# A change to a kernel

A Trainium2 kernel in Tile for eight cores. Each change is traced through the code before it is run; then its result is given, and at the end why.

## The inputs

From the reference program:

~~~python
D_MODEL = 1024
BATCH = 1
SEQ = 512
DEPTH = 1
N_META = 16
FOURIER_GROUPS = 4
FOURIER_GROUP_DIM = 128
FOURIER_WIDTH = FOURIER_GROUPS * FOURIER_GROUP_DIM
CONV_HEADS = 8
CONV_HEAD_DIM = 64
CONV_WIDTH = CONV_HEADS * CONV_HEAD_DIM
CONV_TAPS = 3
N_BRANCHES = 2
D_FF = 2816
RMS_EPS = 1e-6
IN_COLS = FOURIER_WIDTH + 3 * CONV_WIDTH + N_BRANCHES * D_MODEL
DILATED_PATTERNS = ((128, 1), (512, 4), (2048, 16))
N_GROUPS = len(DILATED_PATTERNS)
HEADS_PER_GROUP = 4
N_HEADS_A = N_GROUPS * HEADS_PER_GROUP
HEAD_DIM = 128
QKV_WIDTH = N_HEADS_A * HEAD_DIM
ATTN_OUT = HEADS_PER_GROUP * HEAD_DIM
CONV_DIM = D_MODEL
CONV_WIDTH_2 = 31
FFN_CONV_WIDTH = 3
N_BUCKETS = 32
MAX_DISTANCE = 2048
IN_WIDTH = 3 * QKV_WIDTH + 2 * CONV_DIM + 2 * D_MODEL
LN_EPS = 1e-5
NEG_INF = -1e30
_drawn_inputs = setup_float32
def setup_float32(seed=0):
    out = dict(first_inputs(seed))
    for name, value in second_inputs(seed + 1).items():
        if name != "x":
            out[name + "_2"] = value
    return out
def setup_float32(seed=0):
    import zlib
    import numpy as np
    out = dict(_drawn_inputs(seed))
    spreads = {}
    factors = {'b_gates': 8.0,
     'conv_b_mix': 7.19,
     'g_mix_post': 3.018,
     'g_ffn_pre': 2.872,
     'conv_b_ffn': 5.981,
     'g_ffn_post': 14.79,
     'b_gate_2': 38.48,
     'conv_ln_b_2': 55.926,
     'ffn_conv_b_2': 23.197,
     'rel_bias_2': 3.258,
     'conv_dw_b_2': 31.187,
     'conv_ln_g_2': 23.206,
     'norm_mix_pre_2': 4.672,
     'norm_mix_post_2': 17.342,
     'norm_ffn_pre_2': 4.257,
     'norm_ffn_post_2': 19.8}
    for name, (base, spread) in spreads.items():
        noise = np.random.default_rng([zlib.crc32(name.encode()), seed]).standard_normal(out[name].shape)
        drawn = base * np.exp(spread * noise) if base else spread * noise
        out[name] = __import__('jax').numpy.asarray(drawn.astype(out[name].dtype))
    for name, factor in factors.items():
        out[name] = (out[name] * factor).astype(out[name].dtype)
    return out
def setup_inputs():
    return {k: jnp.asarray(v).astype(jnp.bfloat16) for k, v in setup_float32(0).items()}
~~~

## The kernel

This version passes the check below. Parts that the changes do not touch are left out, as marked.

~~~python
import numpy as np
import ml_dtypes
import concourse.bass as bass
from concourse import mybir
BF = mybir.dt.bfloat16
F32 = mybir.dt.float32
HF = mybir.dt.float16
ALU = mybir.AluOpType
ACTF = mybir.ActivationFunctionType
AX = mybir.AxisListType
ET = mybir.EngineType
D = 1024
L1 = 528
NEG = -1e30
GROUP = [list(range(8))]
def input_shard_spec():
    return {
        "w_down": (None, ("core_a", "core_b", "hbm"), None),
        "w_down_2": (None, ("core_a", "core_b", "hbm"), None),
    }
def _bf(a):
    return np.ascontiguousarray(np.asarray(a, np.float32)).astype(ml_dtypes.bfloat16)
def _dft_tables():
    c = np.arange(128)
    ang = 2 * np.pi * ((c[:, None] * c[None, :]) % 128) / 128
    feat = np.concatenate([np.cos(ang), np.sin(ang)], 1) / np.sqrt(128.0)
    t = np.arange(L1)
    seq = np.zeros((2, L1, 2, 264))
    for hf in range(2):
        tp = (15 + 64 * np.arange(8)[:, None] + 33 * hf + np.arange(33)[None, :]).reshape(-1)
        a = 2 * np.pi * ((t[:, None] * tp[None, :]) % L1) / L1
        seq[hf, :, 0] = np.cos(a) / np.sqrt(L1)
        seq[hf, :, 1] = -np.sin(a) / np.sqrt(L1)
    return feat.astype(np.float16), seq.reshape(2 * L1, 528).astype(np.float16)
def _bucket(dist):
    d = np.maximum(dist, 1).astype(np.float32)
    large = 16 + (np.log(d / np.float32(16)) / np.float32(np.log(2048 / 16)) * np.float32(16)).astype(np.int32)
    large = np.minimum(large, 31)
    return np.where(dist < 16, dist, large)
def _bias_tables():
    dist = 543 - np.arange(800)
    valid = dist >= 0
    b = _bucket(np.maximum(dist, 0))
    onehot = np.zeros((32, 800))
    onehot[b[valid], np.arange(800)[valid]] = 1.0
    mask = np.full((3, 800), NEG)
    mask[0][valid & (dist <= 128)] = 0.0
    mask[1][valid & (dist % 4 == 0)] = 0.0
    mask[2][valid & (dist % 16 == 0)] = 0.0
    return _bf(onehot), _bf(mask)
def kernel(tc, ins, outs):
    nc = tc.nc
    out = outs[0]
    pid = nc.partition_id()
    hf = pid % 2
    g4 = pid // 2
    feat_np, seq_np = _dft_tables()
    onehot_np, mask_np = _bias_tables()
    feat_d = nc.inline_tensor(feat_np, name="feat_tab")
# ... lines 60 to 63 left out
    bvec_d = nc.dram_tensor("bvec_scratch", [3, 768], BF)
    sb = tc.sbuf_pool(name="sb", bufs=1)
    psp = tc.psum_pool(name="ps", bufs=8)
    with sb as P, psp as PS, tc.manual_schedule(engines={ET.Activation, ET.Pool, ET.SP}):
        def T(shape, dt, name, tag=None):
            return P.tile(shape, dt, name=name, tag=tag or name)
        def bank(dt=F32):
            return PS.tile([128, 512 if dt == F32 else 1024], dt, name="bank", tag="bank")
        mm = nc.tensor.matmul
        V = nc.vector
        A = nc.scalar
        G = nc.gpsimd
        def bc(ap, shape):
            return ap.to_broadcast(shape)
        def after(dma, gate):
            tc.add_manual_dep(
                dma.ins, gate.ins.name,
                mybir.DependencyInfo(mybir.DependencyClass.Sync, mybir.DependencyReason.DATA),
                reason="keep prefetch behind the exchange",
            )
        tick = T([128, 8], F32, "tick")
        nticks = [0]
        def mark():
            i = nticks[0]
            nticks[0] += 1
            return G.memset(tick[:, i:i + 1], 0.0)
        def win(base, steps):
            return bass.AP(base.tensor, base.offset, [list(base.ap[0])] + [list(q) for q in steps])
        def r8(name):
            return ins[name][0].rearrange("(k p) -> k p", p=128)
        LNEXP = "natural_log_exp_and_others"
        A.preload_act_table_set(LNEXP)
        idf = T([128, 256], BF, "ident")
        ident = idf[:, 0:128]
# ... lines 98 to 102 left out
        V.memset(eps5[:], 1e-5)
        onesh = T([128, 128], HF, "onesh")
        V.memset(onesh[:], 1.0)
        onesf = T([128, 128], F32, "onesf")
        V.memset(onesf[:], 1.0)
        xt = T([128, 5, D], BF, "xt", "xt")
        x2 = ins["x"][0]
        vg = T([8, 128], BF, "vg")
        nc.scalar.dma_start(out=idf[:], in_=ident_d[:, :])
        nc.scalar.dma_start(out=vg[:], in_=r8("g_mix_pre"))
        nc.sync.dma_start(out=xt[0:16, 4, :], in_=ins["meta_tokens"][:, :])
        for i in range(4):
            nc.sync.dma_start(out=xt[:, i, :], in_=x2[128 * i:128 * i + 128, :])
        def wcols(t, src, off, n):
            return nc.sync.dma_start(
                out=t, in_=src[:, bass.ds(off, n)].rearrange("(k p) n -> p k n", p=128)
            )
        w1 = ins["w_in"][0]
        w1s = {}
        w1t = T([128, 8, 768], BF, "w1t", "w1t")
        w1s = {"u": w1t[:, :, 0:128], "c": w1t[:, :, 128:256], "v": w1t[:, :, 256:384], "b": w1t[:, :, 384:512],
               "g0": w1t[:, :, 512:640], "g1": w1t[:, :, 640:768]}
        feat = T([128, 256], HF, "feat")
        seq = T([128, 5, 2, 264], HF, "seq")
        wcols(w1s["u"], w1, g4 * 128, 128)
        wcols(w1s["c"], w1, g4 * 128 + 512, 128)
        v0 = T([6, 128], BF, "v0")
        for i in range(2):
            nc.scalar.dma_start(out=v0[i:i + 1, :], in_=ins["b_gates"][:, bass.ds(pid * 256 + 128 * i, 128)])
        nc.scalar.dma_start(out=v0[2:5, :], in_=ins["conv_w_mix"][0][:, bass.ds(g4 * 128, 128)])
        nc.scalar.dma_start(out=v0[5:6, :], in_=ins["conv_b_mix"][:, bass.ds(g4 * 128, 128)])
        nc.scalar.dma_start(out=feat[:], in_=feat_d[:, :])
        wcols(w1s["v"], w1, g4 * 128 + 1536, 128)
        wcols(w1s["b"], w1, g4 * 128 + 1024, 128)
        wcols(w1t[:, :, 512:768], w1, pid * 256 + 2048, 256)
        nc.sync.dma_start(
            out=seq[:, 0:4], in_=seq_d[bass.ds(hf * L1, 512), :].rearrange("(i p) (a t) -> p i a t", p=128, a=2)
        )
        nc.sync.dma_start(
            out=seq[0:16, 4], in_=seq_d[bass.ds(hf * L1 + 512, 16), :].rearrange("p (a t) -> p a t", a=2)
        )
        def wfull(src, kt, name, tag, parts=2):
            t = T([128, kt, D], BF, name, tag)
            w = D // parts
            for q in range(parts):
                d = nc.sync.dma_start(out=t[:, :, w * q:w * q + w], in_=src[:, w * q:w * q + w].rearrange("(k p) n -> p k n", p=128))
                if q == 0:
                    first = d
            return t, first
        def wup_load(src, name):
            t = T([128, 8, 2, 352], BF, name, "wup")
            for a in range(2):
                nc.sync.dma_start(
                    out=t[:, :, a, :],
                    in_=src[:, bass.ds(pid * 352 + 2816 * a, 352)].rearrange("(k p) n -> p k n", p=128),
                )
            return t
        def wdown_load(src, name):
            t = T([128, 3, D], BF, name, "wdown")
            d = nc.sync.dma_start(out=t[:, 0:2, :], in_=src[0:256, :].rearrange("(k p) n -> p k n", p=128))
            nc.sync.dma_start(out=t[0:96, 2, :], in_=src[256:352, :])
            return t, d
        wc, _ = wfull(ins["w_conv_out"][0], 4, "wc", "w4b")
        wf, _ = wfull(ins["w_fourier"][0], 4, "wf", "w4a")
        xo = T([66, D], BF, "xo")
        V.memset(xo[64:66, :], 0.0)
        nc.sync.dma_start(out=xo[0:1, :], in_=ins["meta_tokens"][15:16, :])
        nc.sync.dma_start(out=xo[1:65, :], in_=x2[bass.ds(pid * 64, 64), :])
        relb = T([32, 12], BF, "relb")
        nc.sync.dma_start(out=relb[:], in_=ins["rel_bias_2"][:, :])
        onehot = T([32, 768], BF, "onehot", "vt")
        nc.sync.dma_start(out=onehot[:], in_=onehot_d[:, bass.ds(32 - hf * 32, 768)])
        bmask = T([3, 768], BF, "bmask", "qT")
        nc.sync.dma_start(out=bmask[:], in_=bmask_d[:, bass.ds(32 - hf * 32, 768)])
        v1 = T([106, 128], BF, "v1")
        gnames = ["g_mix_post", "g_ffn_pre", "g_ffn_post", "norm_mix_pre_2", "norm_mix_post_2", "norm_ffn_pre_2",
                  "norm_ffn_post_2", "conv_ln_g_2", "conv_ln_b_2"]
        for i, nm in enumerate(gnames):
            nc.sync.dma_start(out=v1[8 * i:8 * i + 8, :], in_=r8(nm))
        nc.sync.dma_start(out=v1[72:103, :], in_=ins["conv_dw_w_2"][0][:, bass.ds(pid * 128, 128)])
        nc.sync.dma_start(out=v1[103:104, :], in_=ins["conv_dw_b_2"][:, bass.ds(pid * 128, 128)])
        for i in range(2):
            nc.sync.dma_start(out=v1[104 + i:105 + i, :], in_=ins["b_gate_2"][:, bass.ds(pid * 256 + 128 * i, 128)])
        v2 = T([16, 352], BF, "v2")
        for b, (wn, bn) in enumerate((("conv_w_ffn", "conv_b_ffn"), ("ffn_conv_w_2", "ffn_conv_b_2"))):
            for a in range(2):
                nc.sync.dma_start(out=v2[8 * b + 4 * a:8 * b + 4 * a + 3, :], in_=ins[wn][0][:, bass.ds(pid * 352 + 2816 * a, 352)])
                nc.sync.dma_start(out=v2[8 * b + 4 * a + 3:8 * b + 4 * a + 4, :], in_=ins[bn][:, bass.ds(pid * 352 + 2816 * a, 352)])
        class Exchange:
            def __init__(self, dsts, mode):
                self.dsts, self.mode, self.n = dsts, mode, 0
                self.incs = {}
            def __enter__(self):
                self.cm = tc.collective(replica_groups=GROUP, shared_outs=list(self.dsts), sems=len(self.dsts))
                self.cc = self.cm.__enter__()
                return self
            def __exit__(self, *e):
                return self.cm.__exit__(*e)
            def send(self, i, src):
                kw = {"rearrange": "R p S f -> S p R f"} if self.mode == "a2a" else {"repeat": "R p f -> S p R f"}
                self.incs[i] = self.cc.remote_dma_broadcast_einops(self.dsts[i], src, remote_sem=self.cc.sems[i], **kw)
            def wait(self, i):
                self.cc.wait_inc(self.cc.sems[i], self.incs[i], acquire=[self.dsts[i]])
        def transpose_vec(src, rows, cols, name):
            ps = bank(BF)
            nc.tensor.transpose(ps[:cols, :rows], src, ident[:rows, :rows])
            t = T([128, rows], F32, name)
            V.tensor_copy(t[:cols, :], ps[:cols, :rows])
            return t
        cg0 = transpose_vec(vg[:], 8, 128, "cg0")
        V.tensor_copy(identh[:], ident)
        ss = T([128, 5], F32, "ss")
        V.memset(ss[:], 1024.0)
        junk = T([128, D], BF, "junk", "fT")
        junk2 = T([128, D], BF, "junk2", "cb")
        hT = T([128, 8, 530], BF, "hT", "big_e")
        V.memset(hT[:, :, 528:530], 0.0)
        for i in (4, 0, 1, 2):
            n = 128 if i < 4 else 16
            A.activation(junk[:n, :], xt[:n, i, :], ACTF.Square, accum_out=ss[:n, i:i + 1])
        V.scalar_tensor_tensor(junk2[:], xt[:, 3, :], 1.0, xt[:, 3, :], ALU.mult, ALU.mult, accum_out=ss[:, 3:4])
        lns = T([128, 5], F32, "lns")
        A.activation(lns[:], ss[:], ACTF.Ln, bias=eps6[:], scale=1.0 / D)
        rst0 = T([128, 5], F32, "rst0")
        A.activation(rst0[:], lns[:], ACTF.Exp, scale=-0.5)
        hTw = T([128, 8, 8, 35], BF, "hTw")
        dg = T([128, 5, 128], F32, "dg", "uacc0")
        for dt in range(8):
            ps = bank(BF)
            for i in (4, 0, 1, 2, 3):
                n = 128 if i < 4 else 16
                col = 0 if i == 4 else 16 + 128 * i
                nc.tensor.transpose(ps[:, col:col + n], xt[:n, i, 128 * dt:128 * dt + 128], ident[:n, :n])
            if dt % 2 == 1:
                A.activation(hT[:, dt, 0:528], ps[:, 0:528], ACTF.Copy, scale=cg0[:, dt:dt + 1])
            else:
                V.tensor_scalar(hT[:, dt, 0:528], ps[:, 0:528], cg0[:, dt:dt + 1], None, ALU.mult)
        for i in range(5):
            n = 128 if i < 4 else 16
            V.tensor_scalar(dg[:n, i, :n], ident[:n, :n], rst0[:n, i:i + 1], None, ALU.mult)
        for k in range(8):
            V.tensor_copy(hTw[:, k], win(hT[:, k, bass.ds(hf * 33 + 14, 483)], [(64, 8), (1, 35)]))
        uT = T([128, L1], HF, "uT", "ubuf0")
        psu = []
        for h in range(2):
            ps = bank()
            for k in range(8):
                mm(ps[:, :264], w1s["u"][:, k, :], hT[:, k, 264 * h:264 * h + 264], start=k == 0, stop=k == 7)
# ... lines 251 to 269 left out
        s1f = T([128, 8, 33], HF, "s1f")
        def cvb(nm, a, n):
            ps = bank()
            w = n * 8
            for k in range(8):
                mm(ps[:, :w], w1s[nm][:, k, :], hTw[:, k, :, a:a + n], start=k == 0, stop=k == 7)
            return ps[:, :w].rearrange("p (s f) -> p s f", s=8)
        pc = cvb("c", 0, 35)
# ... lines 278 to 301 left out
        with Exchange([e1[:], e1f[:]], "a2a") as ex:
# ... lines 303 to 315 left out
            for i in range(5):
                n = 128 if i < 4 else 16
                for a in range(2):
                    mm(psy[:, :264], pq[:n, i, 128 * a:128 * a + 128], seq[:n, i, a, :], start=(i == 0 and a == 0), stop=(i == 4 and a == 1))
            V.tensor_copy(s1f[:], psy[:, :264].rearrange("p (s f) -> p s f", s=8))
            ex.send(1, s1f[:])
            mk = mark()
            ex.wait(0)
            ex.wait(1)
        wo1, dma = wfull(ins["w_out"][0], 8, "wo1", "w8", parts=4)
        after(dma, mk)
        wup1 = wup_load(ins["w_up"][0], "wup1")
        c1 = transpose_vec(v1[:], 106, 128, "c1")
        def gv(name):
            i = gnames.index(name)
            return c1[:, 8 * i:8 * i + 8]
        c2 = T([128, 3, 16], F32, "c2")
        for i, n in enumerate((128, 128, 96)):
            ps = bank(BF)
            nc.tensor.transpose(ps[:n, :16], v2[:, 128 * i:128 * i + n], ident[:16, :16])
            V.tensor_copy(c2[:n, i, :], ps[:n, :16])
        res = T([128, 8, 66], F32, "res", "resA")
        for q in range(2):
            ps = bank(BF)
            for d4 in range(4):
                dt = 4 * q + d4
                nc.tensor.transpose(ps[:, 66 * d4:66 * d4 + 66], xo[:, 128 * dt:128 * dt + 128], ident[:66, :66])
            V.tensor_copy(res[:, 4 * q:4 * q + 4, :], ps[:, :264].rearrange("p (a b) -> p a b", a=4))
        bv = T([3, 768], BF, "bv", "w2cg")
        for h in range(2):
            ps = bank()
            rel3 = win(relb[:, bass.ds(g4, 9)], [(4, 3)])
            mm(ps[:3, :384], rel3, onehot[:, 384 * h:384 * h + 384], start=True, stop=True)
            V.tensor_tensor(bv[:, 384 * h:384 * h + 384], ps[:3, :384], bmask[:, 384 * h:384 * h + 384], ALU.add)
        nc.scalar.dma_start(out=bvec_d[:, :], in_=bv[:])
        KR = {(0, 0): (0, 256), (0, 1): (0, 256), (0, 2): (0, 256), (1, 0): (128, 384), (1, 1): (0, 512), (1, 2): (0, 512)}
        btab = {}
        for (t, g), (k0, kn) in KR.items():
            bt = T([128, kn], BF, "bt%d%d" % (t, g))
            o = 288 - 256 * t + k0
            base = bvec_d[g:g + 1, o:o + 1]
            nc.scalar.dma_start(out=bt[:], in_=bass.AP(base.tensor, base.offset, [[64, 4], [1, 32], [1, kn]]))
            btab[t, g] = bt
        def stat(sq, n, eps, name):
            ps = bank()
            for k in range(8):
                mm(ps[:, :n], onesh[:], sq[:, k, :], start=k == 0, stop=k == 7)
            st = T([128, n], F32, name + "s", "std%d" % n)
            A.activation(st[:], ps[:, :n], ACTF.Ln, bias=eps[:], scale=1.0 / D)
            rs = T([128, n], F32, name + "r", "rstd%d" % n)
            A.activation(rs[:], st[:], ACTF.Exp, scale=-0.5)
            return rs
        def post_norm_add(halves, n, gpost, res_in, name):
            sq = T([128, 8, n], HF, name + "sq", "sq")
            t1 = T([128, 8, n], F32, name + "t1", "tC")
            for h in range(2):
                A.activation(sq[:, 4 * h:4 * h + 4, :], halves[h], ACTF.Square)
                V.tensor_tensor(t1[:, 4 * h:4 * h + 4, :], halves[h], bc(gpost[:, 4 * h:4 * h + 4].unsqueeze(2), [128, 4, n]), ALU.mult)
            rs = stat(sq, n, eps6, name)
            new = T([128, 8, n], F32, name + "res", {"n1": "resB", "n3": "resA", "n5": "resB", "n7": "resA"}[name])
            for h in range(2):
                sl = slice(4 * h, 4 * h + 4)
                V.tensor_tensor(t1[:, sl], t1[:, sl], bc(rs[:].unsqueeze(1), [128, 4, n]), ALU.mult)
                V.tensor_tensor(new[:, sl], t1[:, sl], res_in[:, sl], ALU.add)
            return new
        def pre_norm(r, n, gpre, ex, dst, name):
            sq = T([128, 8, n], HF, name + "sq", "sq")
            hg = T([128, 8, n], F32, name + "hg", "tD")
            for h in range(2):
                sl = slice(4 * h, 4 * h + 4)
                A.activation(sq[:, sl], r[:, sl], ACTF.Square)
                G.tensor_tensor(hg[:, sl], r[:, sl], bc(gpre[:, sl].unsqueeze(2), [128, 4, n]), ALU.mult)
            rs = stat(sq, n, eps6, name)
            m = n // 2
            for q in range(2):
                V.tensor_tensor(dst[:, q], hg[:, :, m * q:m * q + m], bc(rs[:, m * q:m * q + m].unsqueeze(1), [128, 8, m]), ALU.mult)
                ex.send(q, dst[:, q].rearrange("p k f -> p (k f)"))
        def tok_mm(w, kts, rhs, n):
            halves = []
            for h in range(2):
                ps = bank()
                for d4 in range(4):
                    dt = 4 * h + d4
                    for k in range(kts):
                        mm(ps[:, n * d4:n * d4 + n], w[:, k, 128 * dt:128 * dt + 128], rhs(k), start=k == 0, stop=k == kts - 1)
                halves.append(ps[:, :4 * n].rearrange("p (a b) -> p a b", a=4))
            return halves
        def gather_pieces(t):
            return [t[:, q].rearrange("p r k f -> p r (k f)") for q in range(2)]
# ... lines 405 to 409 left out
        def gview(e, lo, n, branch, h):
            return e[:, 4 * branch + 2 * h:4 * branch + 2 * h + 2, lo:lo + 2 * n].rearrange("p r (a f) -> p r a f", a=2)
        def pairs(ap):
            return ap.rearrange("p (r a) f -> p r a f", a=2)
# ... lines 414 to 423 left out
        e2 = T([128, 2, 8, 8, 33], HF, "e2", "big_e")
# ... lines 425 to 430 left out
        wdn1, dma = wdown_load(ins["w_down"][0], "wdn1")
        after(dma, mk)
        w2 = ins["w_in_2"][0]
        w2k = T([128, 8, 3, 128], BF, "w2k")
        w2v = T([128, 8, 3, 128], BF, "w2v")
        w2r = {nm: T([128, 8, 128], BF, "w2" + nm) for nm in ("cv", "cg")}
        w2g = T([128, 8, 256], BF, "w2g")
        w2q = T([128, 8, 3, 128], BF, "w2q", "w4b")
        for nm, off in (("cg", 5632), ("cv", 4608)):
            wcols(w2r[nm][:], w2, pid * 128 + off, 128)
        wcols(w2g[:], w2, pid * 256 + 6656, 256)
        for t, base in ((w2k, 1536), (w2q, 0)):
            for g in range(3):
                wcols(t[:, :, g, :], w2, g4 * 128 + (base + 512 * g), 128)
        NP, ND = 12, 14
        diag = T([128, NP, 128], BF, "diag", "w1t")
        for k in range(NP):
            G.tensor_scalar(diag[:, k, :], ident[:], c1[:, 72 + k:73 + k], 0.0, ALU.mult, ALU.add)
        def ffn(wup, wdn, e, evac, blk, name):
            n = e.shape[-1]
            fT = T([128, 3, 512], HF, name + "f", "fT")
            msz = (128, 128, 96)
            bufs = {}
            def up(i, q):
                m = msz[i]
                for a in range(2):
                    if q == 0:
                        bufs[i, a] = T([128, 514], HF, name + "buf%d%d" % (i, a), "ubuf%d" % (2 * (i % 2) + a))
                    ps = bank()
                    for k in range(8):
                        mm(ps[:m, :8 * n], wup[:, k, a, 128 * i:128 * i + m], e[:, q, :, k, :], start=k == 0, stop=k == 7)
                    evac(bufs[i, a], ps, m, q)
            def finish(i):
                m = msz[i]
                accs = []
                for a in range(2):
                    buf = bufs[i, a]
                    cc = c2[:, i, 8 * blk + 4 * a:8 * blk + 4 * a + 4]
                    ac = T([128, 512], F32, name + "acc%d%d" % (i, a), "uacc%d" % (2 * (i % 2) + a))
                    G.tensor_scalar(ac[:m, :], buf[:m, 0:512], cc[:m, 0:1], cc[:m, 3:4], ALU.mult, ALU.add)
                    V.scalar_tensor_tensor(ac[:m, :], buf[:m, 1:513], cc[:m, 1:2], ac[:m, :], ALU.mult, ALU.add)
                    V.scalar_tensor_tensor(ac[:m, :], buf[:m, 2:514], cc[:m, 2:3], ac[:m, :], ALU.mult, ALU.add)
                    accs.append(ac)
                ge = T([128, 512], HF, name + "ge%d" % i, "ge%d" % (i % 2))
                A.activation(ge[:m, :], accs[0][:m, :], ACTF.Gelu_apprx_tanh)
                V.tensor_tensor(fT[:m, i, :], ge[:m, :], accs[1][:m, :], ALU.mult)
            up(0, 0)
            up(1, 0)
# ... lines 479 to 509 left out
            return halves, mk
        def evac1(buf, ps, m, q):
            v = ps[:m, :264].rearrange("p (s f) -> p s f", s=8)
            o = buf[:m, 1:513].rearrange("p (s f) -> p s f", s=8)
            if q == 0:
                A.activation(o[:, :, 0:32], v[:, :, 1:33], ACTF.Copy)
                V.tensor_copy(buf[:m, 0:1], v[:, 0, 0:1])
            else:
                A.activation(o[:, :, 32:64], v[:, :, 0:32], ACTF.Copy)
                V.memset(buf[:m, 513:514], 0.0)
        def evac2(buf, ps, m, q):
            v = ps[:m, :256].rearrange("p (s f) -> p s f", s=8)
            A.activation(buf[:m, 2:514].rearrange("p (s f) -> p s f", s=8)[:, :, 32 * q:32 * q + 32], v, ACTF.Copy)
            if q == 0:
                V.memset(buf[:m, 0:2], 0.0)
        f1, mk = ffn(wup1, wdn1, e2, evac1, 0, "f1")
        for g in range(3):
            d = wcols(w2v[:, :, g, :], w2, g4 * 128 + (3072 + 512 * g), 128)
            if g == 0:
                after(d, mk)
        r2 = post_norm_add(f1, 64, gv("g_ffn_post"), r1[:, :, 1:65], "n3")
        h3 = T([128, 2, 8, 32], HF, "h3", "hs")
        e4 = T([128, 2, 8, 8, 32], HF, "e4", "big_e")
        with Exchange(gather_pieces(e4), "ag") as ex:
            pre_norm(r2, 64, gv("norm_mix_pre_2"), ex, h3, "n4")
            mk = mark()
# ... lines 536 to 540 left out
        wat, _ = wfull(ins["w_attn_out_2"][0], 4, "wat", "w4a")
        wo2, _ = wfull(ins["w_out_2"][0], 8, "wo2", "w8")
        wup2 = wup_load(ins["w_up_2"][0], "wup2")
        wdn2, _ = wdown_load(ins["w_down_2"][0], "wdn2")
        def proj(w, rhs, n=512):
            ps = bank()
            for k in range(8):
                mm(ps[:, :n], w(k), rhs(k), start=k == 0, stop=k == 7)
            return ps
# ... lines 550 to 553 left out
        cb = T([128, 542], HF, "cb")
        V.memset(cb[:, 0:30], 0.0)
        for q in range(2):
            pg = proj(lambda k: w2r["cg"][:, k, :], lambda k: e4[:, q, :, k, :], 256)
            pvv = proj(lambda k: w2r["cv"][:, k, :], lambda k: e4[:, q, :, k, :], 256)
            A.activation(sg[:, 256 * q:256 * q + 256], pg[:, :256], ACTF.Sigmoid)
            V.tensor_tensor(cb[:, 30:542].rearrange("p (s a f) -> p s a f", s=8, a=2)[:, :, q, :],
                            sg[:, 256 * q:256 * q + 256].rearrange("p (s f) -> p s f", s=8),
                            pvv[:, :256].rearrange("p (s f) -> p s f", s=8), ALU.mult)
        for i in range(2):
            ps = proj(lambda k: w2g[:, k, 128 * i:128 * i + 128], full)
            A.activation(s5[:, :, 64 + 64 * i:128 + 64 * i], ps[:, :].rearrange("p (s f) -> p s f", s=8), ACTF.Sigmoid,
                         bias=c1[:, 104 + i:105 + i])
        A.preload_act_table_set(LNEXP)
        hq = T([128, 8, 8, 32], HF, "hq", "hTw")
        V.tensor_copy(hq[:], win(e4[:, bass.ds(hf, 1)], [(256, 8), (32, 8), (1, 32)]))
        h3T = T([128, 8, 8, 64], HF, "h3T", "big_r")
        for q in range(2):
            A.activation(h3T[:, :, :, 32 * q:32 * q + 32].rearrange("p k r f -> p r k f"), e4[:, q], ACTF.Copy)
        accD = T([128, 512], F32, "accD", "uacc1")
        accP = T([128, 512], F32, "accP", "uacc2")
        tapw = lambda k: c1[:, 72 + k:73 + k]
        k0 = NP + ND
        tmpP = T([128, 512], F32, "tmpP", "uacc3")
        G.tensor_scalar(accP[:], cb[:, k0:k0 + 512], tapw(k0), 0.0, ALU.mult, ALU.add)
        for k in range(k0 + 1, 31):
            G.tensor_scalar(tmpP[:], cb[:, k:k + 512], tapw(k), 0.0, ALU.mult, ALU.add)
            G.tensor_tensor(accP[:], accP[:], tmpP[:], ALU.add)
        V.tensor_scalar(accD[:], cb[:, NP:NP + 512], tapw(NP), c1[:, 103:104], ALU.mult, ALU.add)
        dtaps = list(range(NP + 1, NP + ND))
        def dve_taps(n):
            for _ in range(n):
                if dtaps:
                    k = dtaps.pop(0)
                    V.scalar_tensor_tensor(accD[:], cb[:, k:k + 512], tapw(k), accD[:], ALU.mult, ALU.add)
        kT = T([128, 3, 512], HF, "kT")
        qT = T([128, 3, 256], HF, "qT")
        vt = T([128, 4, 384], HF, "vt")
        for g in range(3):
            dve_taps(3)
            ps = proj(lambda k: w2k[:, k, g, :], full)
            A.activation(kT[:, g, :], ps[:, :], ACTF.Copy)
            ps = proj(lambda k: w2q[:, k, g, :], lambda k: hq[:, :, k, :], 256)
            A.activation(qT[:, g, :], ps[:, :256], ACTF.Copy, scale=float(128 ** -0.5))
        for i in range(4):
            ps = bank()
            for k in range(8):
                mm(ps[:, :384], h3T[:, k, 2 * i:2 * i + 2, :].rearrange("p r f -> p (r f)"), w2v[:, k].rearrange("p g n -> p (g n)"), start=k == 0, stop=k == 7)
            A.activation(vt[:, i, :], ps[:, :384], ACTF.Copy)
            dve_taps(1)
        dve_taps(31)
        ptt = T([128, 2, 11, 128], HF, "ptt", "seq")
        sc = {}
        def scores(t):
            banks = []
            mxs = T([128, 3], F32, "mxs%d" % t)
            for g in range(3):
                k0, kn = KR[t, g]
                ps = bank()
                mm(ps[:, :kn], flip[:], btab[t, g][:], start=True, stop=False)
                mm(ps[:, :kn], qT[:, g, 128 * t:128 * t + 128], kT[:, g, k0:k0 + kn], start=False, stop=True)
                V.reduce_max(mxs[:, g:g + 1], ps[:, :kn], AX.X)
                banks.append(ps)
            ngm = T([128, 1], F32, "ngm%d" % t)
            V.tensor_reduce(ngm[:], mxs[:], AX.X, ALU.max, negate=True)
            sums = T([128, 3], F32, "sums%d" % t)
            prs = []
            for g in range(3):
                k0, kn = KR[t, g]
                pr = T([128, 512], HF, "pr%d%d" % (t, g), "pr%d" % g)
                A.activation(pr[:, :kn], banks[g][:, :kn], ACTF.Exp, bias=ngm[:], accum_out=sums[:, g:g + 1])
                prs.append(pr)
            den = T([128, 1], F32, "den%d" % t)
            V.reduce_sum(den[:], sums[:], AX.X)
            rden = T([128, 1], F32, "rden%d" % t)
            V.reciprocal(rden[:], den[:])
            sc[t] = (prs, rden)
        def trans(t):
            prs, rden = sc[t]
            tiles = []
            for g in range(3):
                k0, kn = KR[t, g]
                pst = bank(HF)
                nk = kn // 128
                for b in range(nk):
                    nc.tensor.transpose(pst[:, 128 * b:128 * b + 128], prs[g][:, 128 * b:128 * b + 128], identh[:])
                V.tensor_copy(ptt[:, t, len(tiles):len(tiles) + nk, :], pst[:, :kn].rearrange("p (a b) -> p a b", a=nk))
                for b in range(nk):
                    tiles.append((g, k0 // 128 + b))
            return tiles
        obs = {}
        def pvmm(t, tiles):
            po = bank()
            for i, (g, kb) in enumerate(tiles):
                mm(po[:, :128], ptt[:, t, i, :], vt[:, kb, 128 * g:128 * g + 128], start=i == 0, stop=i == len(tiles) - 1)
            ob = T([128, 128], HF, "ob%d" % t)
            V.tensor_scalar(ob[:], po[:, :128], sc[t][1][:], None, ALU.mult)
            obs[t] = ob
        def outt(t):
            pot = bank(HF)
            nc.tensor.transpose(pot[:, :128], obs[t][:], identh[:])
            V.tensor_copy(s5o[:, 4 * t:4 * t + 4, :], pot[:, :128].rearrange("p (s f) -> p s f", s=4))
        psc = bank()
        for k in range(NP):
            mm(psc[:, :], diag[:, k, :], cb[:, k:k + 512], start=k == 0, stop=k == NP - 1)
        V.tensor_tensor(accD[:], accD[:], psc[:, :], ALU.add)
        V.tensor_tensor(s5[:, :, 0:64], accD[:].rearrange("p (s f) -> p s f", s=8), accP[:].rearrange("p (s f) -> p s f", s=8), ALU.add)
        e5 = T([128, 8, 192], HF, "e5", "e1")
        e5o = T([128, 8, 32], HF, "e5o", "e1f")
        with Exchange([e5[:]], "a2a") as ex:
            ex.send(0, s5[:])
            ex.wait(0)
        scores(0)
        scores(1)
        tl0 = trans(0)
        pvmm(0, tl0)
        craw = e5[:, :, 0:64]
        psm = bank()
        for k in range(8):
            mm(psm[:, :64], onesh[:], craw[:, k, :], start=k == 0, stop=k == 7)
        mean = T([128, 64], F32, "mean")
        A.activation(mean[:], psm[:, :64], ACTF.Copy, scale=1.0 / D)
        xc = T([128, 8, 64], F32, "xc", "tA")
        V.tensor_tensor(xc[:], craw, bc(mean[:].unsqueeze(1), [128, 8, 64]), ALU.subtract)
# ... lines 678 to 703 left out
        for h in range(2):
            sl = slice(4 * h, 4 * h + 4)
            V.tensor_tensor(pairs(ma2[:, sl, :]), gview(e5, 64, 64, 0, h), pairs(ya2[h]), ALU.mult)
            V.tensor_tensor(mg2[:, sl, :], ma2[:, sl, :], mb2[:, sl, :], ALU.add)
        mx2 = tok_mm(wo2, 8, lambda k: mg2[:, k, :], 64)
        r3 = post_norm_add(mx2, 64, gv("norm_mix_post_2"), r2[:], "n5")
        h4 = T([128, 2, 8, 32], HF, "h4", "hs")
        e6 = T([128, 2, 8, 8, 32], HF, "e6", "big_e")
        with Exchange(gather_pieces(e6), "ag") as ex:
            pre_norm(r3, 64, gv("norm_ffn_pre_2"), ex, h4, "n6")
            A.preload_act_table_set("gelu_apprx_tanh_and_others")
            ex.wait(0)
            ex.wait(1)
        f2, _ = ffn(wup2, wdn2, e6, evac2, 1, "f2")
        r4 = post_norm_add(f2, 64, gv("norm_ffn_post_2"), r3[:], "n7")
        rb = T([128, 8, 64], BF, "rb")
        fin = T([64, D], BF, "fin", "xo")
        ef = T([64, 2, 8, 512], BF, "ef", "w8")
        with Exchange([ef[:, 0], ef[:, 1]], "ag") as ex:
            for h in range(2):
                A.activation(rb[:, 4 * h:4 * h + 4], r4[:, 4 * h:4 * h + 4], ACTF.Copy)
                ps = bank(BF)
                for d4 in range(4):
                    nc.tensor.transpose(ps[:64, 128 * d4:128 * d4 + 128], rb[:, 4 * h + d4, :], ident[:])
# ... lines 728 to 734 left out
~~~

## The check

Each version is built for the chip and then run in the instruction-level simulator with its race detector on. The run must end, and the outputs must be finite and agree with the reference within bounds. A version can fail by a data race, a semaphore race, a deadlock, NaN or inf, wrong values, a read of memory that it has not written, or a refusal by the build. The simulator fills memory that was never written with NaN and refuses most reads of bytes that still belong to an earlier tile. Tile gives a tile its slot at its first write; tiles of one tag take their slots in the order in which the code first writes them, while other ready work may be reordered; a deadlock over slots is found when the kernel is built. The race detector takes semaphore waits and drains, with what follows from them, as order. Queue order serves between TensorE's matmuls and transposes, except in the row-tile case below; on another engine it does not order a compute instruction's write after an earlier compute instruction's read, whatever the distance. It also counts as data races, when nothing orders them, two engines on one PSUM bank and 32-partition quadrant, reads included; two matmuls from different row tiles of one tiling mode into one bank and quadrant; and two Pool instructions in which different Q7 cores both read or both write the same 16 partitions, the cores being counted from each operand's start partition. A wait on an engine's compute instruction covers its earlier compute instructions. Most reads of SBUF or PSUM bytes last written under another tensor's name are refused, padding included.

## Change 1, to the kernel above

~~~diff
--- before.py
+++ after.py
@@ -105,14 +105,20 @@
         V.memset(onesh[:], 1.0)
         onesf = T([128, 128], F32, "onesf")
         V.memset(onesf[:], 1.0)
+        def warm(src, n, cols):
+            ps = bank()
+            for _ in range(n):
+                mm(ps[:, :cols], onesh[:], src, start=True, stop=True)
         xt = T([128, 5, D], BF, "xt", "xt")
         x2 = ins["x"][0]
         vg = T([8, 128], BF, "vg")
         nc.scalar.dma_start(out=idf[:], in_=ident_d[:, :])
-        nc.scalar.dma_start(out=vg[:], in_=r8("g_mix_pre"))
-        nc.sync.dma_start(out=xt[0:16, 4, :], in_=ins["meta_tokens"][:, :])
-        for i in range(4):
+        nc.sync.dma_start(out=xt[:, 0, :], in_=x2[0:128, :])
+        nc.scalar.dma_start(out=xt[0:16, 4, :], in_=ins["meta_tokens"][:, :])
+        for i in range(1, 4):
             nc.sync.dma_start(out=xt[:, i, :], in_=x2[128 * i:128 * i + 128, :])
+        G.dma_start(out=vg[:], in_=r8("g_mix_pre"))
+        warm(win(onesh[:], [(0, 4), (1, 128)]), 8, 512)
         def wcols(t, src, off, n):
             return nc.sync.dma_start(
                 out=t, in_=src[:, bass.ds(off, n)].rearrange("(k p) n -> p k n", p=128)
@@ -127,20 +133,19 @@
         wcols(w1s["u"], w1, g4 * 128, 128)
         wcols(w1s["c"], w1, g4 * 128 + 512, 128)
         v0 = T([6, 128], BF, "v0")
-        for i in range(2):
-            nc.scalar.dma_start(out=v0[i:i + 1, :], in_=ins["b_gates"][:, bass.ds(pid * 256 + 128 * i, 128)])
-        nc.scalar.dma_start(out=v0[2:5, :], in_=ins["conv_w_mix"][0][:, bass.ds(g4 * 128, 128)])
-        nc.scalar.dma_start(out=v0[5:6, :], in_=ins["conv_b_mix"][:, bass.ds(g4 * 128, 128)])
-        nc.scalar.dma_start(out=feat[:], in_=feat_d[:, :])
+        G.dma_start(out=v0[0:2, :], in_=ins["b_gates"][0, bass.ds(pid * 256, 256)].rearrange("(a p) -> a p", p=128))
+        G.dma_start(out=v0[2:5, :], in_=ins["conv_w_mix"][0][:, bass.ds(g4 * 128, 128)])
+        G.dma_start(out=v0[5:6, :], in_=ins["conv_b_mix"][:, bass.ds(g4 * 128, 128)])
+        G.dma_start(out=feat[:], in_=feat_d[:, :])
         wcols(w1s["v"], w1, g4 * 128 + 1536, 128)
         wcols(w1s["b"], w1, g4 * 128 + 1024, 128)
-        wcols(w1t[:, :, 512:768], w1, pid * 256 + 2048, 256)
         nc.sync.dma_start(
             out=seq[:, 0:4], in_=seq_d[bass.ds(hf * L1, 512), :].rearrange("(i p) (a t) -> p i a t", p=128, a=2)
         )
         nc.sync.dma_start(
             out=seq[0:16, 4], in_=seq_d[bass.ds(hf * L1 + 512, 16), :].rearrange("p (a t) -> p a t", a=2)
         )
+        wcols(w1t[:, :, 512:768], w1, pid * 256 + 2048, 256)
         def wfull(src, kt, name, tag, parts=2):
             t = T([128, kt, D], BF, name, tag)
             w = D // parts
@@ -163,31 +168,32 @@
             nc.sync.dma_start(out=t[0:96, 2, :], in_=src[256:352, :])
             return t, d
         wc, _ = wfull(ins["w_conv_out"][0], 4, "wc", "w4b")
-        wf, _ = wfull(ins["w_fourier"][0], 4, "wf", "w4a")
         xo = T([66, D], BF, "xo")
         V.memset(xo[64:66, :], 0.0)
         nc.sync.dma_start(out=xo[0:1, :], in_=ins["meta_tokens"][15:16, :])
         nc.sync.dma_start(out=xo[1:65, :], in_=x2[bass.ds(pid * 64, 64), :])
+        wf, _ = wfull(ins["w_fourier"][0], 4, "wf", "w4a")
         relb = T([32, 12], BF, "relb")
         nc.sync.dma_start(out=relb[:], in_=ins["rel_bias_2"][:, :])
         onehot = T([32, 768], BF, "onehot", "vt")
         nc.sync.dma_start(out=onehot[:], in_=onehot_d[:, bass.ds(32 - hf * 32, 768)])
         bmask = T([3, 768], BF, "bmask", "qT")
         nc.sync.dma_start(out=bmask[:], in_=bmask_d[:, bass.ds(32 - hf * 32, 768)])
-        v1 = T([106, 128], BF, "v1")
         gnames = ["g_mix_post", "g_ffn_pre", "g_ffn_post", "norm_mix_pre_2", "norm_mix_post_2", "norm_ffn_pre_2",
                   "norm_ffn_post_2", "conv_ln_g_2", "conv_ln_b_2"]
-        for i, nm in enumerate(gnames):
-            nc.sync.dma_start(out=v1[8 * i:8 * i + 8, :], in_=r8(nm))
-        nc.sync.dma_start(out=v1[72:103, :], in_=ins["conv_dw_w_2"][0][:, bass.ds(pid * 128, 128)])
-        nc.sync.dma_start(out=v1[103:104, :], in_=ins["conv_dw_b_2"][:, bass.ds(pid * 128, 128)])
-        for i in range(2):
-            nc.sync.dma_start(out=v1[104 + i:105 + i, :], in_=ins["b_gate_2"][:, bass.ds(pid * 256 + 128 * i, 128)])
-        v2 = T([16, 352], BF, "v2")
-        for b, (wn, bn) in enumerate((("conv_w_ffn", "conv_b_ffn"), ("ffn_conv_w_2", "ffn_conv_b_2"))):
+        v1a = T([24, 128], BF, "v1a")
+        v1b = T([82, 128], BF, "v1b")
+        for i in range(3):
+            G.dma_start(out=v1a[8 * i:8 * i + 8, :], in_=r8(gnames[i]))
+        def convvec(wn, bn, name):
+            v = T([8, 352], BF, name)
+            w = ins[wn][0][:, bass.ds(pid * 352, 3168)]
             for a in range(2):
-                nc.sync.dma_start(out=v2[8 * b + 4 * a:8 * b + 4 * a + 3, :], in_=ins[wn][0][:, bass.ds(pid * 352 + 2816 * a, 352)])
-                nc.sync.dma_start(out=v2[8 * b + 4 * a + 3:8 * b + 4 * a + 4, :], in_=ins[bn][:, bass.ds(pid * 352 + 2816 * a, 352)])
+                G.dma_start(out=v[3 * a:3 * a + 3, :], in_=w[:, 2816 * a:2816 * a + 352])
+            b = ins[bn][0, bass.ds(pid * 352, 3168)]
+            G.dma_start(out=v[6:8, :], in_=bass.AP(b.tensor, b.offset, [[2816, 2], [1, 352]]))
+            return v
+        v2a = convvec("conv_w_ffn", "conv_b_ffn", "v2a")
         class Exchange:
             def __init__(self, dsts, mode):
                 self.dsts, self.mode, self.n = dsts, mode, 0
@@ -217,26 +223,27 @@
         junk2 = T([128, D], BF, "junk2", "cb")
         hT = T([128, 8, 530], BF, "hT", "big_e")
         V.memset(hT[:, :, 528:530], 0.0)
-        for i in (4, 0, 1, 2):
+        for i in (4, 0, 1, 3):
             n = 128 if i < 4 else 16
             A.activation(junk[:n, :], xt[:n, i, :], ACTF.Square, accum_out=ss[:n, i:i + 1])
-        V.scalar_tensor_tensor(junk2[:], xt[:, 3, :], 1.0, xt[:, 3, :], ALU.mult, ALU.mult, accum_out=ss[:, 3:4])
+        V.scalar_tensor_tensor(junk2[:], xt[:, 2, :], 1.0, xt[:, 2, :], ALU.mult, ALU.mult, accum_out=ss[:, 2:3])
         lns = T([128, 5], F32, "lns")
         A.activation(lns[:], ss[:], ACTF.Ln, bias=eps6[:], scale=1.0 / D)
         rst0 = T([128, 5], F32, "rst0")
         A.activation(rst0[:], lns[:], ACTF.Exp, scale=-0.5)
         hTw = T([128, 8, 8, 35], BF, "hTw")
         dg = T([128, 5, 128], F32, "dg", "uacc0")
+        pst8 = [bank(BF) for _ in range(8)]
+        for i in (4, 0, 1, 2, 3):
+            n = 128 if i < 4 else 16
+            col = 0 if i == 4 else 16 + 128 * i
+            for dt in range(8):
+                nc.tensor.transpose(pst8[dt][:, col:col + n], xt[:n, i, 128 * dt:128 * dt + 128], ident[:n, :n])
         for dt in range(8):
-            ps = bank(BF)
-            for i in (4, 0, 1, 2, 3):
-                n = 128 if i < 4 else 16
-                col = 0 if i == 4 else 16 + 128 * i
-                nc.tensor.transpose(ps[:, col:col + n], xt[:n, i, 128 * dt:128 * dt + 128], ident[:n, :n])
-            if dt % 2 == 1:
-                A.activation(hT[:, dt, 0:528], ps[:, 0:528], ACTF.Copy, scale=cg0[:, dt:dt + 1])
+            if dt in (2, 5, 7):
+                A.activation(hT[:, dt, 0:528], pst8[dt][:, 0:528], ACTF.Copy, scale=cg0[:, dt:dt + 1])
             else:
-                V.tensor_scalar(hT[:, dt, 0:528], ps[:, 0:528], cg0[:, dt:dt + 1], None, ALU.mult)
+                V.tensor_scalar(hT[:, dt, 0:528], pst8[dt][:, 0:528], cg0[:, dt:dt + 1], None, ALU.mult)
         for i in range(5):
             n = 128 if i < 4 else 16
             V.tensor_scalar(dg[:n, i, :n], ident[:n, :n], rst0[:n, i:i + 1], None, ALU.mult)
@@ -325,15 +332,29 @@
         wo1, dma = wfull(ins["w_out"][0], 8, "wo1", "w8", parts=4)
         after(dma, mk)
         wup1 = wup_load(ins["w_up"][0], "wup1")
-        c1 = transpose_vec(v1[:], 106, 128, "c1")
+        for i in range(3, 9):
+            G.dma_start(out=v1b[8 * i - 24:8 * i - 16, :], in_=r8(gnames[i]))
+        G.dma_start(out=v1b[48:79, :], in_=ins["conv_dw_w_2"][0][:, bass.ds(pid * 128, 128)])
+        G.dma_start(out=v1b[79:80, :], in_=ins["conv_dw_b_2"][:, bass.ds(pid * 128, 128)])
+        G.dma_start(out=v1b[80:82, :], in_=ins["b_gate_2"][0, bass.ds(pid * 256, 256)].rearrange("(a p) -> a p", p=128))
+        v2b = convvec("ffn_conv_w_2", "ffn_conv_b_2", "v2b")
+        c1a = transpose_vec(v1a[:], 24, 128, "c1a")
+        c1b = []
         def gv(name):
             i = gnames.index(name)
-            return c1[:, 8 * i:8 * i + 8]
-        c2 = T([128, 3, 16], F32, "c2")
-        for i, n in enumerate((128, 128, 96)):
-            ps = bank(BF)
-            nc.tensor.transpose(ps[:n, :16], v2[:, 128 * i:128 * i + n], ident[:16, :16])
-            V.tensor_copy(c2[:n, i, :], ps[:n, :16])
+            return c1a[:, 8 * i:8 * i + 8] if i < 3 else c1b[0][:, 8 * i - 24:8 * i - 16]
+        msz = (128, 128, 96)
+        def ffn_vecs(v, name):
+            c = T([128, 3, 8], F32, name)
+            for i, n in enumerate(msz):
+                ps = bank(BF)
+                nc.tensor.transpose(ps[:n, :8], v[:, 128 * i:128 * i + n], ident[:8, :8])
+                V.tensor_copy(c[:n, i, :], ps[:n, :8])
+            dgf = T([96, 6, 96], HF, name + "dg")
+            for j in range(6):
+                V.tensor_scalar(dgf[:, j, :], ident[:96, :96], c[:96, 2, j:j + 1], None, ALU.mult)
+            return c, dgf
+        c2a, dga = ffn_vecs(v2a, "c2a")
         res = T([128, 8, 66], F32, "res", "resA")
         for q in range(2):
             ps = bank(BF)
@@ -347,15 +368,6 @@
             rel3 = win(relb[:, bass.ds(g4, 9)], [(4, 3)])
             mm(ps[:3, :384], rel3, onehot[:, 384 * h:384 * h + 384], start=True, stop=True)
             V.tensor_tensor(bv[:, 384 * h:384 * h + 384], ps[:3, :384], bmask[:, 384 * h:384 * h + 384], ALU.add)
-        nc.scalar.dma_start(out=bvec_d[:, :], in_=bv[:])
-        KR = {(0, 0): (0, 256), (0, 1): (0, 256), (0, 2): (0, 256), (1, 0): (128, 384), (1, 1): (0, 512), (1, 2): (0, 512)}
-        btab = {}
-        for (t, g), (k0, kn) in KR.items():
-            bt = T([128, kn], BF, "bt%d%d" % (t, g))
-            o = 288 - 256 * t + k0
-            base = bvec_d[g:g + 1, o:o + 1]
-            nc.scalar.dma_start(out=bt[:], in_=bass.AP(base.tensor, base.offset, [[64, 4], [1, 32], [1, kn]]))
-            btab[t, g] = bt
         def stat(sq, n, eps, name):
             ps = bank()
             for k in range(8):
@@ -442,14 +454,25 @@
         for t, base in ((w2k, 1536), (w2q, 0)):
             for g in range(3):
                 wcols(t[:, :, g, :], w2, g4 * 128 + (base + 512 * g), 128)
-        NP, ND = 12, 14
+        nc.sync.dma_start(out=bvec_d[:, :], in_=bv[:])
+        KR = {(0, 0): (0, 256), (0, 1): (0, 256), (0, 2): (0, 256), (1, 0): (128, 384), (1, 1): (0, 512), (1, 2): (0, 512)}
+        btab = {}
+        for (t, g), (k0, kn) in KR.items():
+            bt = T([128, kn], BF, "bt%d%d" % (t, g))
+            o = 288 - 256 * t + k0
+            base = bvec_d[g:g + 1, o:o + 1]
+            nc.sync.dma_start(out=bt[:], in_=bass.AP(base.tensor, base.offset, [[64, 4], [1, 32], [1, kn]]))
+            btab[t, g] = bt
+        NP, ND = 12, 12
+        c1b.append(transpose_vec(v1b[:], 82, 128, "c1b"))
+        c2b, dgb = ffn_vecs(v2b, "c2b")
+        tapw = lambda k: c1b[0][:, 48 + k:49 + k]
         diag = T([128, NP, 128], BF, "diag", "w1t")
         for k in range(NP):
-            G.tensor_scalar(diag[:, k, :], ident[:], c1[:, 72 + k:73 + k], 0.0, ALU.mult, ALU.add)
-        def ffn(wup, wdn, e, evac, blk, name):
+            G.tensor_scalar(diag[:, k, :], ident[:], tapw(k), 0.0, ALU.mult, ALU.add)
+        def ffn(wup, wdn, e, evac, cvec, dgf, name):
             n = e.shape[-1]
             fT = T([128, 3, 512], HF, name + "f", "fT")
-            msz = (128, 128, 96)
             bufs = {}
             def up(i, q):
                 m = msz[i]
@@ -462,14 +485,25 @@
                     evac(bufs[i, a], ps, m, q)
             def finish(i):
                 m = msz[i]
+                if i == 2:
+                    pcs = []
+                    for a in range(2):
+                        pc = bank()
+                        for j in range(3):
+                            mm(pc[:m, :512], dgf[:m, 3 * a + j, :m], bufs[i, a][:m, j:j + 512], start=j == 0, stop=j == 2)
+                        pcs.append(pc)
+                    ge = T([128, 512], HF, name + "ge%d" % i, "ge%d" % (i % 2))
+                    A.activation(ge[:m, :], pcs[0][:m, :], ACTF.Gelu_apprx_tanh, bias=cvec[:m, i, 6:7])
+                    V.scalar_tensor_tensor(fT[:m, i, :], pcs[1][:m, :], cvec[:m, i, 7:8], ge[:m, :], ALU.add, ALU.mult)
+                    return
                 accs = []
                 for a in range(2):
                     buf = bufs[i, a]
-                    cc = c2[:, i, 8 * blk + 4 * a:8 * blk + 4 * a + 4]
+                    cc = cvec[:, i, :]
                     ac = T([128, 512], F32, name + "acc%d%d" % (i, a), "uacc%d" % (2 * (i % 2) + a))
-                    G.tensor_scalar(ac[:m, :], buf[:m, 0:512], cc[:m, 0:1], cc[:m, 3:4], ALU.mult, ALU.add)
-                    V.scalar_tensor_tensor(ac[:m, :], buf[:m, 1:513], cc[:m, 1:2], ac[:m, :], ALU.mult, ALU.add)
-                    V.scalar_tensor_tensor(ac[:m, :], buf[:m, 2:514], cc[:m, 2:3], ac[:m, :], ALU.mult, ALU.add)
+                    G.tensor_scalar(ac[:m, :], buf[:m, 0:512], cc[:m, 3 * a:3 * a + 1], cc[:m, 6 + a:7 + a], ALU.mult, ALU.add)
+                    V.scalar_tensor_tensor(ac[:m, :], buf[:m, 1:513], cc[:m, 3 * a + 1:3 * a + 2], ac[:m, :], ALU.mult, ALU.add)
+                    V.scalar_tensor_tensor(ac[:m, :], buf[:m, 2:514], cc[:m, 3 * a + 2:3 * a + 3], ac[:m, :], ALU.mult, ALU.add)
                     accs.append(ac)
                 ge = T([128, 512], HF, name + "ge%d" % i, "ge%d" % (i % 2))
                 A.activation(ge[:m, :], accs[0][:m, :], ACTF.Gelu_apprx_tanh)
@@ -522,7 +556,7 @@
             A.activation(buf[:m, 2:514].rearrange("p (s f) -> p s f", s=8)[:, :, 32 * q:32 * q + 32], v, ACTF.Copy)
             if q == 0:
                 V.memset(buf[:m, 0:2], 0.0)
-        f1, mk = ffn(wup1, wdn1, e2, evac1, 0, "f1")
+        f1, mk = ffn(wup1, wdn1, e2, evac1, c2a, dga, "f1")
         for g in range(3):
             d = wcols(w2v[:, :, g, :], w2, g4 * 128 + (3072 + 512 * g), 128)
             if g == 0:
@@ -563,23 +597,22 @@
         for i in range(2):
             ps = proj(lambda k: w2g[:, k, 128 * i:128 * i + 128], full)
             A.activation(s5[:, :, 64 + 64 * i:128 + 64 * i], ps[:, :].rearrange("p (s f) -> p s f", s=8), ACTF.Sigmoid,
-                         bias=c1[:, 104 + i:105 + i])
+                         bias=c1b[0][:, 80 + i:81 + i])
         A.preload_act_table_set(LNEXP)
         hq = T([128, 8, 8, 32], HF, "hq", "hTw")
         V.tensor_copy(hq[:], win(e4[:, bass.ds(hf, 1)], [(256, 8), (32, 8), (1, 32)]))
         h3T = T([128, 8, 8, 64], HF, "h3T", "big_r")
         for q in range(2):
-            A.activation(h3T[:, :, :, 32 * q:32 * q + 32].rearrange("p k r f -> p r k f"), e4[:, q], ACTF.Copy)
+            V.tensor_copy(h3T[:, :, :, 32 * q:32 * q + 32].rearrange("p k r f -> p r k f"), e4[:, q])
         accD = T([128, 512], F32, "accD", "uacc1")
         accP = T([128, 512], F32, "accP", "uacc2")
-        tapw = lambda k: c1[:, 72 + k:73 + k]
         k0 = NP + ND
         tmpP = T([128, 512], F32, "tmpP", "uacc3")
         G.tensor_scalar(accP[:], cb[:, k0:k0 + 512], tapw(k0), 0.0, ALU.mult, ALU.add)
         for k in range(k0 + 1, 31):
             G.tensor_scalar(tmpP[:], cb[:, k:k + 512], tapw(k), 0.0, ALU.mult, ALU.add)
             G.tensor_tensor(accP[:], accP[:], tmpP[:], ALU.add)
-        V.tensor_scalar(accD[:], cb[:, NP:NP + 512], tapw(NP), c1[:, 103:104], ALU.mult, ALU.add)
+        V.tensor_scalar(accD[:], cb[:, NP:NP + 512], tapw(NP), c1b[0][:, 79:80], ALU.mult, ALU.add)
         dtaps = list(range(NP + 1, NP + ND))
         def dve_taps(n):
             for _ in range(n):
@@ -590,17 +623,11 @@
         qT = T([128, 3, 256], HF, "qT")
         vt = T([128, 4, 384], HF, "vt")
         for g in range(3):
-            dve_taps(3)
+            dve_taps(4)
             ps = proj(lambda k: w2k[:, k, g, :], full)
             A.activation(kT[:, g, :], ps[:, :], ACTF.Copy)
             ps = proj(lambda k: w2q[:, k, g, :], lambda k: hq[:, :, k, :], 256)
             A.activation(qT[:, g, :], ps[:, :256], ACTF.Copy, scale=float(128 ** -0.5))
-        for i in range(4):
-            ps = bank()
-            for k in range(8):
-                mm(ps[:, :384], h3T[:, k, 2 * i:2 * i + 2, :].rearrange("p r f -> p (r f)"), w2v[:, k].rearrange("p g n -> p (g n)"), start=k == 0, stop=k == 7)
-            A.activation(vt[:, i, :], ps[:, :384], ACTF.Copy)
-            dve_taps(1)
         dve_taps(31)
         ptt = T([128, 2, 11, 128], HF, "ptt", "seq")
         sc = {}
@@ -653,6 +680,8 @@
             pot = bank(HF)
             nc.tensor.transpose(pot[:, :128], obs[t][:], identh[:])
             V.tensor_copy(s5o[:, 4 * t:4 * t + 4, :], pot[:, :128].rearrange("p (s f) -> p s f", s=4))
+        scores(0)
+        scores(1)
         psc = bank()
         for k in range(NP):
             mm(psc[:, :], diag[:, k, :], cb[:, k:k + 512], start=k == 0, stop=k == NP - 1)
@@ -663,8 +692,11 @@
         with Exchange([e5[:]], "a2a") as ex:
             ex.send(0, s5[:])
             ex.wait(0)
-        scores(0)
-        scores(1)
+        for i in range(4):
+            ps = bank()
+            for k in range(8):
+                mm(ps[:, :384], h3T[:, k, 2 * i:2 * i + 2, :].rearrange("p r f -> p (r f)"), w2v[:, k].rearrange("p g n -> p (g n)"), start=k == 0, stop=k == 7)
+            A.activation(vt[:, i, :], ps[:, :384], ACTF.Copy)
         tl0 = trans(0)
         pvmm(0, tl0)
         craw = e5[:, :, 0:64]
@@ -714,7 +746,7 @@
             A.preload_act_table_set("gelu_apprx_tanh_and_others")
             ex.wait(0)
             ex.wait(1)
-        f2, _ = ffn(wup2, wdn2, e6, evac2, 1, "f2")
+        f2, _ = ffn(wup2, wdn2, e6, evac2, c2b, dgb, "f2")
         r4 = post_norm_add(f2, 64, gv("norm_ffn_post_2"), r3[:], "n7")
         rb = T([128, 8, 64], BF, "rb")
         fin = T([64, D], BF, "fin", "xo")
~~~

### Trace

1. Inventory, in diff order.
- `warm`: one PSUM bank, eight 512-column matmuls on `onesh`. The x loads are reordered; `xt[0:16, 4]` moves to the scalar queue, `vg` to Pool.
- `v0` and `feat` loads move to Pool; `b_gates` becomes one two-row DMA. The g0/g1 columns of `w1t` load after `seq`.
- `wf` loads after `xo`. `v1` splits into `v1a` [24,128] and `v1b` [82,128]; `v2` into `v2a`/`v2b` [8,352] through `convvec`.
- Squares: tile 3 on ScalarE, tile 2 on VectorE. Transposes of x go to eight banks held together, `pst8`.
- `v1b`/`v2b` loads sit on Pool after `wup1`; `c1a`, `c2a`, and diagonals `c2adg` [96,6,96].
- The `bvec_d` store and `btab` loads move from the scalar queue to the sync queue, past the w2 loads.
- `ND` goes 14 to 12; `tapw` uses `c1b`. `finish(2)` uses matmuls. `h3T` copies go to VectorE.
- `scores(0)`, `scores(1)` move ahead of `psc`; the `vt` block moves behind the e5 exchange.

2. `warm`: the source `win(onesh[:], [(0, 4), (1, 128)])` names 4*128 = 512 fp16 columns, and the output is 512 fp32 = 2 KiB, one bank. `V.memset(onesh[:], 1.0)` wrote the source. Nobody reads the result, and each matmul has `start=True`. Closed.

3. x loads: are all rows read by the squares written? Tiles 0 to 3 are loaded in full by `i=0` and `range(1, 4)`; tile 4 is used with n = 16. `ss` is memset whole, and columns 4,0,1,3 come from ScalarE and column 2 from VectorE. All five are covered before `Ln`.

4. `pst8`: do eight live banks deadlock? The warm bank has no reader and the cg0 bank is freed by its `tensor_copy`. First writes go dt = 0..7 at i = 4, columns 0..15; the middle trip i = 1 writes 144..271; the last, i = 3, writes 400..527. 528*2 = 1056 bytes fit in 2048. Evacuation needs `cg0`, whose bank precedes these. No cycle; the next bank, in `psu`, needs only one of the eight to be evacuated. Byte offsets 0 and 32 + 256i with even counts suit the paired transpose writes the Trainium skill describes (PSUM page).

5. `convvec` bounds: pid = 7 gives start 2464, and 2464 + 3168 = 5632 = 2*2816, the full width. Rows 0..2 are taps for a = 0, rows 3..5 for a = 1, rows 6..7 biases with step 2816. The reads `3 * a + 1`, `6 + a` match. All eight rows are written before the transpose.

6. Vectors: `v1a` holds names 0..2 in rows 0..23. `v1b` holds names 3..8 in 0..47, taps in 48..78, the conv bias in 79, gates in 80..81. `tapw(k)` = 48+k, `79:80` and `80 + i` agree. `c1b` is appended before `tapw` is first called for `diag`; `gv` for indices 3 and up is called later.

7. Moved store: who else uses the slot of `bv`? The line is `bv = T([3, 768], BF, "bv", "w2cg")`. The w2 tiles are `w2r = {nm: T([128, 8, 128], BF, "w2" + nm) for nm in ("cv", "cg")}`, and `tag or name` makes the second one's tag "w2cg". The pool has `bufs=1`, so `bv` and `w2cg` share one slot.

8. First writes in that tag: `bv` is written by `V.tensor_tensor` in both halves (columns 0..383, 384..767). `w2cg` is written by the first trip of `for nm, off in (("cg", 5632), ("cv", 4608))`, through `wcols`, which is `nc.sync.dma_start`. That write needs the slot, hence the release of `bv`, which depends on all of its accessors.

9. Accessors of `bv`: the last is now `nc.sync.dma_start(out=bvec_d[:, :], in_=bv[:])`, placed after the cg, cv, g, k and q loads. Formerly it was on the scalar queue and ahead of them in the code. Can it run early? `tc.manual_schedule(engines={ET.Activation, ET.Pool, ET.SP})` lists SP, so that queue keeps the written order. The cg load is ahead of the store on SP. It waits for the release of `bv`; the release waits for the store; the store waits behind the cg load. The cycle holds for every core and for any reordering of TensorE and VectorE. No other slot of tag "w2cg" exists.

10. Does a smaller dependency save it, such as the load simply overwriting `bv`? That would need the slot handed over while a reader is outstanding. The release comes after all accessors, so the slot is not handed over. The cycle stands.

11. Diagonals: `dgf[:m, 3 * a + j, :m]` is [96,96] fp16, the moving operand `bufs[i, a][:m, j:j + 512]` ends at 514 for j = 2, the buffer's width. Each `pc` uses one bank, start at j = 0, stop at j = 2. `scalar_tensor_tensor` takes one PSUM tensor input and writes fp16 to SBUF: legal. ffn's driving lines are partly left out, so bank pressure there is not judged.

12. Taps: PE 0..11, DVE 12..23, Pool 24..30, 31 in all. `range(13, 24)` has 11 entries; three calls of four drain them.

13. Attention order: `pr%d` is shared by t = 0 and 1, so the second exps wait for `trans(0)`. ScalarE keeps written order, so the `vt` copies sit behind them. Banks then held: 3 for scores(1), 4 for `vt`, `psc` freed by VectorE, leaving the eighth for the first transpose of `trans(0)`. Its transposes finish, `pr0` is freed, and exp proceeds. 3 + 4 + 1 = 8 just fits.

14. Weighing: the only fault followed to an end is the slot cycle between `bv` and `w2cg` on the in-order SP queue. It is certain on every schedule and would be met while the kernel is built, before any value is computed. The forecast is a deadlock over slots.

Verdict before the run: it deadlocks (chance of passing: 3 in 100).

### Result

The version deadlocked.

~~~text
concourse.bass_interp.DeadlockException: Deadlock detected!
Tile w2cg_699 (needed by I-702, InstDMACopy from kernel.py::123) is waiting for a slot of tag 'w2cg' (without tag= or offset=, a tile's tag is its name) of pool 'sb' (bufs=1); all of that tag's slots are held by bv_488.
If the tiles on a line above must be live at the same time, raise bufs= for their tag or give some of them another tag.
Core 0, ins I-703, InstDMACopy from kernel.py::123 deadlocked waiting for instruction I-702, InstDMACopy from kernel.py::123 to start in instruction I-703
Core 0, ins I-704, InstDMACopy from kernel.py::123 deadlocked waiting for instruction I-703, InstDMACopy from kernel.py::123 to start in instruction I-704
Core 0, ins I-711, InstDMACopy from kernel.py::457 deadlocked waiting for instruction I-710, InstDMACopy from kernel.py::123 to start in instruction I-711
Core 0, ins I-713, InstDMACopy from kernel.py::464 deadlocked waiting for instruction I-711, InstDMACopy from kernels/tile_own_a
~~~

## Trying a fix

Steps 7 to 10 found this fault. I-702 is the "cg" load through wcols (line 123), waiting for the one "w2cg" slot that bv_488 holds; I-703 onward queue behind it. The message is cut at its last line. The bv store must precede that load on SP, which costs no space.

~~~diff
--- before.py
+++ after.py
@@ -449,4 +449,5 @@
         w2g = T([128, 8, 256], BF, "w2g")
         w2q = T([128, 8, 3, 128], BF, "w2q", "w4b")
+        nc.sync.dma_start(out=bvec_d[:, :], in_=bv[:])
         for nm, off in (("cg", 5632), ("cv", 4608)):
             wcols(w2r[nm][:], w2, pid * 128 + off, 128)
@@ -455,5 +456,4 @@
             for g in range(3):
                 wcols(t[:, :, g, :], w2, g4 * 128 + (base + 512 * g), 128)
-        nc.sync.dma_start(out=bvec_d[:, :], in_=bv[:])
         KR = {(0, 0): (0, 256), (0, 1): (0, 256), (0, 2): (0, 256), (1, 0): (128, 384), (1, 1): (0, 512), (1, 2): (0, 512)}
         btab = {}
~~~

The store now leads the cg load on SP and needs only bv, whose inputs were loaded earlier, so bv is released before its slot is wanted. No tile is added. The btab loads still follow the store. What the deadlock may have hidden remains: the full PSUM count of 3 + 4 + 1 banks around trans(0), and the two extra banks in finish(2) beside left-out lines. Chance of passing: 73 in 100.

The patched version passed the check.

The run confirms that the cycle is gone; the patched version was not run on a chip. The patch cures the fault for the check and keeps the store on the sync queue. It gives up the store's place behind the w2 loads, which now queue behind it. "bv is released before its slot is wanted" is too strong: the cg load may still wait for the store. A separate tag for `bv` would also break this cycle, for 768 * 2 = 1536 bytes per partition.

## Why change 1 failed

A slot with `bufs=1` passes on only after every accessor of its tile, so no access to that tile may stand behind the next tile's first write on a queue that keeps the written order. That follows from Tile's release rule and from `ET.SP` in `manual_schedule`. Before the change the store was on the scalar queue, and no load into the shared slot stood ahead of it there.

On a chip. The build stops while the instructions are being ordered, so no program exists and nothing reaches a chip.

The trace in hindsight. The forecast was right. Steps 7 to 9 decided it: the shared tag, the single slot, the release that depends on the store, and the in-order SP queue. Recounted and agreeing are 2464 + 3168 = 5632, the `v1b` rows 48..78, 79 and 80..81, the 12 + 12 + 7 taps, and the columns up to 527. Step 10's doubt about an early handover of the slot is settled by the message. The message names no PSUM bank, so it says nothing on the bank counts of steps 4 and 13; the patched version passed with those lines unchanged. Step 11 left the bank pressure in `ffn` open because its driving lines are partly left out; that code too passed unchanged.

To carry over. When an access to a tile is moved, within a manually ordered queue or to another one, list every tile that shares its tag, names built from strings included. Check that no first write that needs this tile's slot stands ahead of the moved access on the same queue, or holds it up through waits on other queues.
